# A change to a kernel

A Trainium2 kernel in Tile. Each change is traced through the code before it is run; then its result is given, and at the end why.

## The inputs

From the reference program:

~~~python
D_MODEL = 1024
BATCH = 1
SEQ = 1024
DEPTH = 1
D_MIX = D_MODEL
D_SGU = D_MIX // 2
SGU_GROUPS = 4
SGU_GROUP_DIM = D_SGU // SGU_GROUPS
CHUNK = 128
N_HEADS = 8
HEAD_DIM = (D_MIX - D_SGU) // N_HEADS
N_KV_HEADS = 2
GQA_GROUP = N_HEADS // N_KV_HEADS
ROT_DIM = HEAD_DIM // 4
ROPE_THETA = 500000.0
IDX_HEADS = 8
IDX_DIM = 64
TOPK_MAX = 256
Q_BLOCK = 128
D_FF = 4 * D_MODEL
EPS = 1e-6
COL_SIZES = (D_SGU, D_SGU,
             N_HEADS * HEAD_DIM,
             N_KV_HEADS * HEAD_DIM,
             N_KV_HEADS * HEAD_DIM,
             IDX_HEADS * IDX_DIM,
             IDX_DIM,
             IDX_HEADS)
D_IN = sum(COL_SIZES)
_first_inputs = first_inputs
_narrow_inputs = first_inputs
RWKV_WIDTH = D_MODEL // 2
RWKV_HEAD = 64
RWKV_HEADS = RWKV_WIDTH // RWKV_HEAD
DECAY_LORA = 64
AAA_LORA = 64
GATE_LORA = 128
LNX_EPS = 64e-5
DECAY_SCALE = math.exp(-0.5)
SSM_WIDTH = D_MODEL // 2
SSM_GROUP = 16
SSM_GROUPS = SSM_WIDTH // SSM_GROUP
SSM_STATE = 64
def setup_inputs(seed=0):
    out = dict(first_inputs(seed))
    for name, value in second_inputs(seed + 1).items():
        if name != "x":
            out[name + "_2"] = value
    return out
def setup_inputs(seed=0):
    import zlib
    import numpy as np
    out = dict(_drawn_inputs(seed))
    spreads = {}
    factors = {}
    for name, (base, spread) in spreads.items():
        noise = np.random.default_rng([zlib.crc32(name.encode()), seed]).standard_normal(out[name].shape)
        drawn = base * np.exp(spread * noise) if base else spread * noise
        out[name] = __import__('jax').numpy.asarray(drawn.astype(out[name].dtype))
    for name, factor in factors.items():
        out[name] = (out[name] * factor).astype(out[name].dtype)
    return out
~~~

## The kernel

This version passes the check below. Parts that the changes do not touch are left out, as marked.

~~~python
import math
from contextlib import ExitStack
import concourse.bass as bass
import concourse.tile as tile
from concourse import mybir
F32 = mybir.dt.float32
F32R = mybir.dt.float32r
I32 = mybir.dt.int32
AF = mybir.ActivationFunctionType
OP = mybir.AluOpType
AX = mybir.AxisListType
PSUM = bass.MemoryType.PSUM
DRAM = bass.MemoryType.DRAM
S = 1024
D = 1024
HALF = 512
P = 128
# ... lines 18 to 20 left out
TAKEN = -3.3e38
BETWEEN = -3.2e38
# ... lines 23 to 28 stand in the diff
    def pool(self, name, bufs=1, space=None, st=None):
        st = st or self.ctx
        if space is None:
            return st.enter_context(self.tc.tile_pool(name=name, bufs=bufs))
        return st.enter_context(self.tc.tile_pool(name=name, bufs=bufs, space=space))
# ... lines 34 to 42 stand in the diff
        nc.tensor.matmul(ps, a[0], b[1], start=False, stop=False)
        nc.tensor.matmul(ps, a[1], b[0], start=False, stop=stop)
# ... lines 45 to 52 left out
    def row_rstd(self, x, n):
        ss = self.tiny.tile([P, 1], F32, name="ss")
        junk = self.sm.tile([P, 1040], mybir.dt.bfloat16, name="sm")[:, :n]
        self.nc.scalar.activation(junk, x, AF.Square, accum_out=ss)
        return self.rstd(ss, 1, 1.0 / n, EPS)
    def load_w(self, w, k0, nk, c0, n):
        nc = self.nc
        raw = self.wraw.tile([P, 1024], F32, name="wraw")[:, :nk * n].rearrange("p (k n) -> p k n", n=n)
        nc.sync.dma_start(raw, w[k0 * P:(k0 + nk) * P, c0:c0 + n].rearrange("(k p) n -> p k n", p=P))
        hl = self.whl.tile([P, 2, 1024], F32R, name="whl")[:, :, :nk * n].rearrange("p a (k n) -> p a k n", n=n)
        self.split(hl[:, 0], hl[:, 1], raw)
# ... lines 64 to 78 stand in the diff
        for a in range(2):
            ps = self.mm.tile([P, 512], F32, name="mm")
            for b in range(4):
                nc.tensor.matmul(ps[:, b * P:(b + 1) * P], cols[:, 4 * a + b:4 * a + b + 1].to_broadcast([P, P]),
                                 self.ident, start=True, stop=True)
            nc.scalar.copy(row[:, a * 512:(a + 1) * 512], ps)
        return row
    def token_major(self, w, kt, c0, n, aT):
        pss = [self.mm.tile([P, 512], F32, name="mm") for j in range(4)]
        for k0 in range(0, kt, 2):
            ws = self.load_w(w, k0, 2, c0, n)
            for j in range(4):
                for k in range(2):
                    a = aT[k0 + k]
                    self.mm3(pss[j][:, :n], (a[0][:, j * P:(j + 1) * P], a[1][:, j * P:(j + 1) * P]), ws[k],
                             k0 + k == 0, k0 + k == kt - 1)
        return pss
    def setup(self):
        nc, I = self.nc, self.I
# ... lines 98 to 104 stand in the diff
        self.acc = self.pool("accp", bufs=4)
        self.rowp = self.pool("rowpp", bufs=ROWS)
        self.sm = self.pool("smp", bufs=4)
        self.mm = self.pool("mm", bufs=4, space=PSUM)
        self.tp = self.pool("tp", bufs=4, space=PSUM)
        self.dram = self.pool("scratch", space=DRAM)
        self.mhalf = self.consts.tile([P, 8], F32, name="mhalf")
        nc.vector.memset(self.mhalf, -0.5)
        jp = self.acc.tile([P, P], I32, name="acc")
        nc.gpsimd.iota(jp, pattern=[[1, P]], base=0, channel_multiplier=-1)
        self.ident = self.consts.tile([P, P], F32, name="ident")
        nc.vector.tensor_scalar(self.ident, jp, 0.0, None, op0=OP.is_equal)
        self.ones = self.consts.tile([P, 1], F32, name="ones")
        nc.vector.memset(self.ones, 1.0)
# ... lines 119 to 122 left out
        self.x_d = [d.tile([P, D], F32, name=f"x_d{t}") for t in range(8)]
        self.z_d = [[d.tile([P, n, HALF], F32, name=f"z_d{h}{g}") for g, n in enumerate((4, 4, 4, 2))] for h in range(2)]
        self.u_d = [[d.tile([P, 512], F32, name=f"u_d{k}_{h}") for h in range(2)] for k in range(4)]
        self.gate_d = [[d.tile([P, HALF], F32, name=f"gate_d{f}_{h}") for h in range(2)] for f in range(16)]
        self.y_d = [[d.tile([P, 4, P], F32, name=f"y_d{t}")] for t in range(8)]
        self.y5_d = [[d.tile([P, 512], F32, name=f"y5_d{k}_{h}") for h in range(2)] for k in range(4)]
    def norm_T(self, row, scale, bias=None):
        nc = self.nc
        ts = None
        for jj in range(2):
# ... lines 133 to 139 stand in the diff
            q = slice(jj * 256, jj * 256 + 256)
            for k2 in range(0, 8, 2):
                ps = self.mm.tile([P, 512], F32, name="mm")
                for kk in range(2):
                    for j in range(2):
                        self.transpose(ps[:, kk * 256 + j * P:kk * 256 + (j + 1) * P],
                                       xs[j][:, (k2 + kk) * P:(k2 + kk + 1) * P])
                for kk in range(2):
# ... lines 148 to 157 stand in the diff
        def row(j):
            x = self.rowp.tile([P, D], F32, name="row")
            self.nc.sync.dma_start(x, src(j))
            return x, x
# ... lines 162 to 185 stand in the diff
        posc = tmp.tile([P, 8], F32, name="posc")
        nc.scalar.copy(posc, ps[:, :8])
        ang = tmp.tile([P, 8, 8], F32, name="ang")
        for j in range(8):
            nc.vector.tensor_scalar(ang[:, :, j], posc, float(ROPE[j]), None, op0=OP.mult)
        self.cos = c.tile([P, 8, 8], F32, name="cos")
# ... lines 192 to 216 stand in the diff
        nc, I = self.nc, self.I
        self.wsT = pool.tile([P, 4, P], F32, name="wsT")
        w = self.acc.tile([P, D], F32, name="acc")
        v = w.rearrange("p (a g s) -> p a g s", a=2, g=4)
        nc.sync.dma_start(v[:, 0], I["w_spatial"][0].rearrange("g t s -> t g s"))
        lower = self.sm.tile([P, 520], F32, name="sm")[:, :P]
# ... lines 223 to 225 left out
        nc.vector.tensor_tensor(v[:, 1], v[:, 0], lower[:, None, :].to_broadcast([P, 4, P]), op=OP.mult)
        ps = self.tp.tile([P, 512], F32, name="tp")
# ... lines 228 to 240 stand in the diff
            if name == "u":
                if j % 2 == 0:
                    z = self.acc.tile([P, D], F32, name="acc")
                    self.zu[j], self.zu[j + 1] = z[:, :512], z[:, 512:]
                nc.scalar.activation(self.zu[j], ps, AF.Gelu_apprx_tanh)
            elif name == "v":
                self.sgu(tt, ps, self.zu[j])
            else:
                qk = self.sm.tile([P, 520], F32, name="sm")
                if name == "q":
                    nc.scalar.copy(qk[:, :512], ps)
                    self.rope(tt, qk, 0, 8)
                elif name == "kvq":
                    nc.scalar.copy(qk[:, 0:128], ps[:, 0:128])
                    nc.scalar.copy(qk[:, 128:384], ps[:, 256:512])
                    nc.scalar.copy(qk[:, 384:512], ps[:, 128:256])
                    nc.sync.dma_start(self.v_d[tt], qk[:, 384:512])
                    self.rope(tt, qk, 512, 6)
                else:
                    nc.scalar.copy(qk[:, :320], ps[:, :320])
                    nc.scalar.activation(self.wi[:, tt, :], ps[:, 320:328], AF.Copy, scale=8 ** -0.5)
                    self.rope(tt, qk, 896, 5)
    def rope(self, tt, qk, c0, nh):
# ... lines 264 to 273 left out
        nc.vector.tensor_tensor(x1, x1, a, op=OP.subtract)
        nc.vector.tensor_tensor(x2, x2, c, op=OP.mult)
        nc.vector.tensor_tensor(x2, x2, b, op=OP.add)
        nc.sync.dma_start(self.qk_d[tt][:, c0:c0 + nh * 64], qk[:, :nh * 64])
    def sgu(self, tt, ps, zu):
        nc = self.nc
        zv = self.sm.tile([P, 520], F32, name="sm")[:, :512]
        nc.scalar.activation(zv, ps, AF.Gelu_apprx_tanh)
        sq = self.sm.tile([P, 520], F32, name="sm")[:, :512]
# ... lines 283 to 289 left out
        mp = self.tp.tile([P, 512], F32, name="tp")
# ... lines 291 to 294 left out
        for g in range(4):
            s = slice(g * P, (g + 1) * P)
            nc.vector.scalar_tensor_tensor(ya[:, s], mp[:, s], self.bs[:, g:g + 1], zu[:, s], op0=OP.add, op1=OP.mult)
        nc.vector.tensor_scalar(ya, ya, self.row_rstd(ya, 512), None, op0=OP.mult)
# ... lines 299 to 302 left out
        self.pp = self.pool("pp" + name, 3, st=st)
        self.vp = self.pool("vp" + name, st=st)
    def ki_stack(self, tts):
        nc = self.nc
        for tt in tts:
            src = self.smS.tile([P, 512], F32, name="smS")
# ... lines 309 to 314 left out
            ps = self.tp.tile([P, 512], F32, name="tp")
# ... lines 316 to 318 left out
    def kv_stack(self, tts):
        nc = self.nc
        for tt in tts:
            src = self.smS.tile([P, 512], F32, name="smS")
# ... lines 323 to 331 left out
            ps = self.tp.tile([P, 512], F32, name="tp")
# ... lines 333 to 339 left out
    def q_stack(self, tt, c0):
        nc = self.nc
        src = self.smS.tile([P, 512], F32, name="smS")
# ... lines 343 to 350 left out
            ps = self.tp.tile([P, 512], F32, name="tp")
# ... lines 352 to 355 left out
    def index_score(self, tt):
        nc = self.nc
        n = (tt + 1) * P
        sc = self.score.tile([P, n], F32, name=f"score{tt}")
# ... lines 360 to 367 left out
                    ps = self.tp.tile([P, 512], F32, name="tp")
# ... lines 369 to 383 left out
    def topk(self, tt):
# ... lines 385 to 388 left out
        sc = self.sel[tt]
# ... lines 390 to 394 left out
    def attend(self, tt, ybT):
        nc = self.nc
        n = (tt + 1) * P
        sc = self.sel[tt]
# ... lines 399 to 402 left out
        for hp in range(4):
# ... lines 404 to 411 left out
                    ps = self.tp.tile([P, 512], F32, name="tp")
# ... lines 413 to 426 left out
            o = self.tp.tile([P, 512], F32, name="tp")[:, :256]
            for sb in range(tt + 1):
                ps = self.tp.tile([P, 512], F32, name="tp")[:, :256]
                for g in range(2):
                    self.transpose(ps[:, g * P:(g + 1) * P], ps_[g][:, sb * P:(sb + 1) * P])
                t = self.pT.tile([P, 2, 256], F32R, name="pT")
                nc.scalar.copy(t[:, 0], ps)
                nc.vector.tensor_tensor(t[:, 1], ps, t[:, 0].bitcast(F32), op=OP.subtract)
                nc.tensor.matmul(o, self.vhl[:, sb, kv, :], t[:, 0], start=(sb == 0), stop=False)
                nc.tensor.matmul(o, self.vhl[:, sb, kv, :], t[:, 1], start=False, stop=(sb == tt))
            t = self.smS.tile([P, 512], F32, name="smS")
            nc.scalar.copy(t[0:64, :256], o[64:128, :])
# ... lines 439 to 441 left out
    def mix_out(self, h, ybT):
        nc, w = self.nc, self.I["w_out"][0]
        ya = []
        for j in range(0, 4, 2):
            t = self.rowp.tile([P, D], F32, name="row")
# ... lines 447 to 449 left out
        mT = []
        for k in range(4):
# ... lines 452 to 454 left out
            t = self.hT.tile([P, 2, 512], F32R, name="hT")
            f = self.sm.tile([P, 520], F32, name="sm")[:, :512]
            nc.vector.tensor_scalar(f, ps, self.goa[:, k:k + 1], None, op0=OP.mult)
            self.split(t[:, 0], t[:, 1], f)
            mT.append((t[:, 0], t[:, 1]))
        ps = self.mm.tile([P, 512], F32, name="mm")
        for k in range(4):
            sq = self.sm.tile([P, 520], F32, name="sm")[:, :512]
            nc.scalar.activation(sq, ybT[k], AF.Square)
            for j in range(4):
                nc.tensor.matmul(ps[:, j:j + 1], sq[:, j * P:(j + 1) * P], self.ones, start=(k == 0 and j == 0),
                                 stop=(k == 3), skip_group_check=True)
        ssb = self.tiny.tile([P, 4], F32, name="ss4")
        nc.scalar.copy(ssb, ps[:, :4])
        rb = self.rstd(ssb, 4, 1.0 / 512, EPS)
        pr = self.mm.tile([P, 512], F32, name="mm")
        for j in range(4):
            nc.tensor.matmul(pr[:, j * P:(j + 1) * P], rb[:, j:j + 1].to_broadcast([P, P]), self.ident, start=True,
                             stop=True)
        for k in range(4):
            t = self.hT.tile([P, 2, 512], F32R, name="hT")
            f = self.sm.tile([P, 520], F32, name="sm")[:, :512]
            nc.vector.scalar_tensor_tensor(f, ybT[k], self.gob[:, k:k + 1], pr, op0=OP.mult, op1=OP.mult)
            self.split(t[:, 0], t[:, 1], f)
            mT.append((t[:, 0], t[:, 1]))
        os = self.token_out(w, mT)
        self.residual(h, os, self.G1, lambda tt: self.I["x"][0, tt * P:(tt + 1) * P, :])
        return os
    def token_out(self, w, aT):
        os = []
        for cb in range(2):
            pss = self.token_major(w, 8, cb * 512, 512, aT)
# ... lines 487 to 493 stand in the diff
        G = self.expand(cols)
        for j in range(4):
# ... lines 496 to 503 stand in the diff
        acc = []
        for fb in range(8):
            fT = []
            for b in range(2):
                ws = []
                for k0 in (0, 4):
                    ws += self.load_w(w_up, k0, 4, fb * 512 + b * 256, 256)
                for m in range(2):
                    ps = self.mm.tile([P, 512], F32, name="mm")
                    for k in range(8):
# ... lines 514 to 521 stand in the diff
            for cb in range(2):
                ws = []
                for k0 in (0, 2):
                    ws += self.load_w(w_down, fb * 4 + k0, 2, cb * 512, 512)
                for jj in (0, 2):
                    pss = [self.mm.tile([P, 512], F32, name="mm") for j in range(2)]
                    for ks in ((0, 1, 2), (3,)):
                        for j in range(2):
                            t = slice((jj + j) * P, (jj + j + 1) * P)
                            for k in ks:
                                self.mm3(pss[j], (fT[k][0][:, t], fT[k][1][:, t]), ws[k], k == 0, k == 3)
                    for j in range(2):
# ... lines 534 to 556 stand in the diff
            self.k16 = self.pool("k16", st=at)
# ... lines 558 to 563 left out
            with ExitStack() as st:
                sg = self.pool("sgup", st=st)
                self.ropep = self.pool("ropep", st=st)
                self.sgu_setup(sg)
                self.attn_pools(st, "A", HALF)
                self.zu = {}
                for b in ("qkw", "kvq", "q"):
                    self.proj(0, hA, b)
# ... lines 572 to 581 left out
                    self.attend(tt, ybA)
# ... lines 583 to 599 stand in the diff
                for tt in range(4, 8):
                    self.index_score(tt)
                rows = self.mix_out(0, ybA)
# ... lines 603 to 609 stand in the diff
                with tc.high_priority(tc.cur_priority - p0):
                    self.kv_stack(range(8))
                ybB = [self.ybp.tile([P, HALF], F32, name="ybT") for k in range(4)]
                for tt in range(4, 8):
                    self.topk(tt)
                    with tc.high_priority(tc.cur_priority - p0):
                        self.attend(tt, ybB)
            rows = self.mix_out(1, ybB)
# ... lines 618 to 628 left out
            self.s5(0)
# ... lines 630 to 635 stand in the diff
            for tt in range(4, 8):
                self.rwkv(tt)
# ... lines 638 to 646 stand in the diff
        n = pool.tile(shape, F32, name=name + "n")
        r = pool.tile(shape, F32, name=name + "r")
        big = 1.5 * 2.0 ** 23
# ... lines 650 to 653 left out
        nc.vector.tensor_scalar(n, n, big, None, op0=OP.add)
        nc.vector.tensor_scalar(n, n, -big, None, op0=OP.add)
# ... lines 656 to 659 left out
            nc.vector.tensor_scalar(r, r, 2 * math.pi * turn, None, op0=OP.add)
# ... lines 661 to 672 stand in the diff
        nc, w = self.nc, self.I["w_in_2"][0]
        xT = self.norm_T(self.xrow(h), self.n1)
        for c0 in range(0, 4352, 256):
            ws = []
            for k0 in (0, 4):
                ws += self.load_w(w, k0, 4, c0, 256)
            for m in range(2):
                f = c0 // P + m
                ps = self.mm.tile([P, 512], F32, name="mm")
# ... lines 682 to 714 stand in the diff
        self.wgu = c.tile([P, 512], F32, name="wgu")
# ... lines 716 to 732 left out
        for e in range(2):
            r = slice(64 * e, 64 * e + 64)
            nc.gpsimd.memset(self.blk[r, r], 1.0)
            for kt in range(4):
                nc.gpsimd.memset(self.ind[r, kt, 2 * kt + e:2 * kt + e + 1], 1.0)
        self.eye2 = c.tile([P, 64], F32, name="eye2")
        nc.vector.tensor_copy(self.eye2[0:64], self.ident[0:64, 0:64])
        nc.vector.tensor_copy(self.eye2[64:128], self.ident[64:128, 64:128])
# ... lines 741 to 751 left out
        self.rk = self.pool("rk", st=st)
# ... lines 753 to 756 left out
    def rwkv(self, tt):
        nc = self.nc
        rk, rk2 = self.rk, self.rk2
# ... lines 760 to 762 left out
        def big(name):
# ... lines 764 to 770 left out
        def ps512():
            return self.tp.tile([P, 512], F32, name="tp")
        def k4(t):
            return t.rearrange("p (k t) -> p k t", k=4)
        def bc(col):
            return col[:, :, None].to_broadcast([P, 4, P])
# ... lines 777 to 782 left out
        pw, pa = ps512(), ps512()
        for kt in range(4):
# ... lines 785 to 787 left out
        sg, a = big("sg"), big("a")
        for kt in range(4):
            f = slice(kt * P, kt * P + P)
            nc.scalar.activation(sg[:, kt, :], pw[:, f], AF.Sigmoid, bias=self.w0[:, kt:kt + 1])
        for kt in range(4):
# ... lines 793 to 795 left out
        for kt in range(4):
            V.tensor_tensor_scan(A[:, kt, :], self.reset, sg[:, kt, :], 0.0, op0=OP.mult, op1=OP.add)
        V.tensor_tensor(sg, A, sg, op=OP.subtract)
        nc.scalar.activation(sg, sg, AF.Exp, scale=-C)
# ... lines 800 to 804 left out
        V.tensor_tensor(kk, zk, bc(self.k_k), op=OP.mult)
        nc.scalar.activation(sq, kk, AF.Square)
        pss = ps512()
        for kt in range(4):
# ... lines 809 to 828 left out
        for src, dst in ((PR[:, 0], None), (Bt, TB), (Kt, TK), (zv, TV)):
# ... lines 830 to 869 left out
        pg, pb = ps512(), ps512()
        G1, W = big("G1"), big("W")
        for kt in range(4):
            f = slice(kt * P, kt * P + P)
            nc.tensor.matmul(pg[:, f], self.wgu[:, f], zw[:, 1, :], start=True, stop=True)
        V.tensor_tensor(zr, zr, bc(self.r_k), op=OP.mult)
        V.tensor_tensor(zr, zr, a, op=OP.mult)
        nc.tensor.matmul(pb, self.blk, flat(zr), start=True, stop=True)
        V.tensor_tensor(W, k4(pb), zv, op=OP.mult)
        V.tensor_tensor(W, W, bc(self.lnb), op=OP.add)
        V.tensor_tensor(W, W, k4(pg), op=OP.mult)
        V.tensor_tensor(G1, k4(pg), bc(self.lnw), op=OP.mult)
        T = rk.tile([P, 8, 32], F32, name="T")
        tmp = rk.tile([P, 8, 32], F32, name="Ttmp")
# ... lines 884 to 892 left out
        for b in range(4):
            for cg in range(4):
                src = self.tt_d[tt][32 * cg + 8 * b:32 * cg + 8 * b + 8]
# ... lines 896 to 898 left out
        for hg in range(2):
            hs = slice(4 * hg, 4 * hg + 4)
            p1, p2, p3 = ps512(), ps512(), ps512()
# ... lines 902 to 918 left out
        for c in range(2):
            q = slice(64 * c, 64 * c + 64)
            pf, ph = ps512(), ps512()
# ... lines 922 to 930 left out
        py = [ps512(), ps512()]
# ... lines 932 to 955 left out
        mu = self.tinyS.tile([P, 8], F32, name="mu8")
        V.tensor_reduce(mu, y, axis=AX.X, op=OP.add)
# ... lines 958 to 965 left out
        for kt in range(4):
            self.transpose(po[:, kt * P:kt * P + P], yt[:, kt, :])
        V.tensor_tensor(G1, k4(po), G1, op=OP.mult)
        V.tensor_tensor(G1, G1, W, op=OP.add)
        nc.sync.dma_start(self.y_d[tt][0], G1)
    def s5_setup(self, st):
        nc, I, tc = self.nc, self.I, self.tc
        V, G = nc.vector, nc.gpsimd
# ... lines 974 to 981 left out
            ps = self.tp.tile([P, 512], F32, name="tp")
# ... lines 983 to 986 left out
        rows = p.tile([16, P], F32, name="rows_re")
        nc.sync.dma_start(rows, I["a_re_2"][0].rearrange("(q e) s -> q (e s)", e=2))
        are = tr(rows, "are")
        rows = p.tile([16, P], F32, name="rows_im")
# ... lines 991 to 994 left out
        rows = p.tile([16, 2, 64], F32, name="rows_dt")
# ... lines 996 to 1000 left out
        V.tensor_tensor(t0, dt, are, op=OP.mult)
# ... lines 1002 to 1024 left out
        V.tensor_tensor(t0, are, are, op=OP.mult)
# ... lines 1026 to 1029 left out
        V.tensor_tensor(t0, nr, are, op=OP.mult)
# ... lines 1031 to 1037 left out
        def cmul(xr, xi, br, bi, or_, oi, neg_i=False):
            shape = [P, 16, 16]
# ... lines 1040 to 1063 left out
        for x, n in ((0, "c_re_2"), (1, "c_im_2")):
            for a in range(2):
                src = w.tile([P, 2, 64], F32, name="csrc")
# ... lines 1067 to 1069 left out
                ps = self.tp.tile([P, 512], F32, name="tp")
# ... lines 1071 to 1075 left out
        G.affine_select(ds, ds, pattern=[[0, 32], [-1, 16]], compare_op=OP.is_equal, fill=0.0, base=-112,
                        channel_multiplier=1)
        pse = [self.tp.tile([P, 512], F32, name="tp") for e in range(2)]
# ... lines 1079 to 1091 left out
        big = p.tile([P, 32, P], F32, name="big")
        for s in range(8):
            r0 = (7 - s) * 16
            ps = self.tp.tile([P, 512], F32, name="tp")
# ... lines 1096 to 1098 left out
        IN = p.tile([P, 32, P], F32, name="big")
        Ef = E.rearrange("p q x s -> p (q x) s")
        for a in range(8):
            ps = self.tp.tile([P, 512], F32, name="tp")
# ... lines 1103 to 1115 left out
    def s5_u(self, kt, h):
        u = self.s5p.tile([P, 8, 64], F32, name="u2")
        src = self.u_d[kt][h].rearrange("(g c) (s n) -> s c g n", c=16, s=8)
# ... lines 1119 to 1121 left out
    def s5(self, h):
# ... lines 1123 to 1129 left out
        for kt in range(4):
            u = self.s5_u(kt, h)
            IN = self.s5p.tile([P, 4, 2, P], F32, name="in5")
            nc.sync.dma_start(IN, self.in_d[:, 4 * kt:4 * kt + 4])
            ps = self.tp.tile([P, 512], F32, name="tp").rearrange("p (x q n) -> p x q n", x=2, q=4)
# ... lines 1135 to 1139 left out
            for x in range(2):
                nc.scalar.copy(X[:, x, 4 * kt:4 * kt + 4, 1:65], ps[:, x])
# ... lines 1142 to 1147 left out
        if h == 0:
            self.s5last = self.consts.tile([P, 2, 16], F32, name="s5last")
            V.tensor_copy(self.s5last, X[:, :, :, 64])
        for kt in range(4):
            u = self.s5_u(kt, h)
            TO = self.s5p.tile([P, 8, P], F32, name="to5")
            nc.sync.dma_start(TO, self.toep_d[:, 8 * kt:8 * kt + 8])
            OU = self.s5p.tile([P, 4, 2, P], F32, name="in5")
            nc.sync.dma_start(OU, self.out_d[:, 4 * kt:4 * kt + 4])
            pse = [self.tp.tile([P, 512], F32, name="tp") for e in range(2)]
            for g in range(8):
# ... lines 1159 to 1161 left out
                for x in range(2):
                    nc.tensor.matmul(o, OU[r, q, x, :], X[r, x, 4 * kt + q, 0:64], start=False, stop=(x == 1))
# ... lines 1164 to 1166 left out
            nc.sync.dma_start(self.y5_d[kt][h], y.rearrange("p g n -> p (g n)"))
    def merge(self, h):
        nc, I = self.nc, self.I
        y5 = []
        for k in range(4):
            f = self.sm.tile([P, 520], F32, name="sm")[:, :512]
            f3 = f.rearrange("p (s n) -> p s n", s=8)
            src = self.y5_d[k][h].rearrange("(s c) (g n) -> g c s n", s=8, g=8)
            for g in range(8):
                nc.sync.dma_start(f3[16 * g:16 * g + 16], src[g])
            t = self.hT.tile([P, 2, 512], F32R, name="hT")
            fp = f.rearrange("p (s n) -> p n s", s=8)
            t4 = t.rearrange("p a (n s) -> p a n s", s=8)
            nc.scalar.copy(t4[:, 0], fp)
            nc.gpsimd.tensor_tensor(t4[:, 1], fp, t4[:, 0].bitcast(F32), op=OP.subtract)
            y5.append((t[:, 0], t[:, 1]))
        sb = []
        for db in range(4):
            wa = self.load_w(I["w_glu_2"][0], 0, 4, db * 256, 256)
            wb = self.load_w(I["w_glu_2"][0], 0, 4, D + db * 256, 256)
            for m in range(2):
                d = db * 2 + m
                ms = slice(m * P, m * P + P)
                pa, pb = (self.mm.tile([P, 512], F32, name="mm") for _ in range(2))
                for ps, ws in ((pb, wb), (pa, wa)):
                    for k in range(4):
                        self.mm3(ps, (ws[k][0][:, ms], ws[k][1][:, ms]), y5[k], k == 0, k == 3)
# ... lines 1194 to 1205 stand in the diff
            for j in range(4):
                nc.sync.dma_start(f[:, j * P:j * P + P], self.y_d[4 * h + j][0][:, k, :])
            self.split(yr[k][:, 0], yr[k][:, 1], f)
        yr = [(t[:, 0], t[:, 1]) for t in yr]
        mT = []
        for db in range(4):
            wp = self.load_w(I["w_rwkv_proj_2"][0], 0, 4, db * 256, 256)
            for m in range(2):
                d = db * 2 + m
                ms = slice(m * P, m * P + P)
                pp = self.mm.tile([P, 512], F32, name="mm")
                for k in range(4):
# ... lines 1218 to 1247 stand in the diff
        K = Kernel(ctx, tc, I, out)
        K.setup()
        K.run()
def kernel(**inputs):
# ... lines 1252 to 1256 left out
    I = {k: nc.dram_tensor(k, v.shape, mybir.dt.from_np(v.dtype), kind="ExternalInput").ap() for k, v in arrays.items()}
    out = nc.dram_tensor("out_0_dram", (1, S, D), F32, kind="ExternalOutput").ap()
# ... lines 1259 to 1262 left out
~~~

## The check

Each version is built for the chip and then run in the instruction-level simulator with its race detector on. The run must end, and the outputs must be finite and agree with the reference within bounds. A version can fail by a data race, a semaphore race, a deadlock, NaN or inf, wrong values, a read of memory that it has not written, or a refusal by the build. The simulator fills memory that was never written with NaN and refuses most reads of bytes that still belong to an earlier tile. Tile gives a tile its slot at its first write; tiles of one tag take their slots in the order in which the code first writes them, while other ready work may be reordered; a deadlock over slots is found when the kernel is built. The race detector takes semaphore waits and drains, with what follows from them, as order. Queue order serves between TensorE's matmuls and transposes, except in the row-tile case below; on another engine it does not order a compute instruction's write after an earlier compute instruction's read, whatever the distance. It also counts as data races, when nothing orders them, two engines on one PSUM bank and 32-partition quadrant, reads included; two matmuls from different row tiles of one tiling mode into one bank and quadrant; and two Pool instructions in which different Q7 cores both read or both write the same 16 partitions, the cores being counted from each operand's start partition. A wait on an engine's compute instruction covers its earlier compute instructions. Most reads of SBUF or PSUM bytes last written under another tensor's name are refused, padding included.

## Change 1, to the kernel above

~~~diff
--- before.py
+++ after.py
@@ -23,6 +23,7 @@
 MASKED = -1.0e30
 WRAW = 3
 ROWS = 2
+URGENT = 1000000
 class Kernel:
     def __init__(self, ctx, tc, I, out):
         self.ctx, self.tc, self.nc, self.I, self.out = ctx, tc, tc.nc, I, out
@@ -34,9 +35,12 @@
     def bcast_rows(self, dst, src_row, n):
         ap = bass.AP(tensor=src_row.tensor, offset=src_row.offset, ap=[[0, P], [1, n]])
         self.nc.sync.dma_start(dst, ap)
+    def urgent(self):
+        return self.tc.high_priority(URGENT)
     def split(self, hi, lo, src):
-        self.nc.scalar.copy(hi, src)
-        self.nc.gpsimd.tensor_tensor(lo, src, hi.bitcast(F32), op=OP.subtract)
+        with self.urgent():
+            self.nc.scalar.copy(hi, src)
+            self.nc.gpsimd.tensor_tensor(lo, src, hi.bitcast(F32), op=OP.subtract)
     def mm3(self, ps, a, b, start, stop):
         nc = self.nc
         nc.tensor.matmul(ps, a[0], b[0], start=start, stop=False)
@@ -64,15 +68,23 @@
         return [(hl[:, 0, k, :], hl[:, 1, k, :]) for k in range(nk)]
     def transpose(self, out, in_):
         self.nc.tensor.transpose(out, in_, self.ident)
-    def load_cols(self, row, n, name, pool=None):
-        nc = self.nc
-        t = self.src.tile([16, P], F32, name="colsrc")[:n]
-        nc.sync.dma_start(t, row.rearrange("(n p) -> n p", p=P))
+    def stage_cols(self, pool, name, rows):
+        nc = self.nc
+        t = pool.tile([P, P], F32, name="stage")
+        r = 0
+        for key, row in rows:
+            n = row.shape[0] // P
+            nc.sync.dma_start(t[r:r + n], row.rearrange("(n p) -> n p", p=P))
+            r += n
         ps = self.tp.tile([P, 512], F32, name="tp")
-        nc.tensor.transpose(ps[:, :n], t, self.ident[:n, :n])
-        c = (pool or self.consts).tile([P, n], F32, name=name)
-        nc.scalar.copy(c, ps[:, :n])
-        return c
+        nc.tensor.transpose(ps[:, :r], t[:r], self.ident[:r, :r])
+        c = self.consts.tile([P, r], F32, name=name)
+        nc.scalar.copy(c, ps[:, :r])
+        r = 0
+        for key, row in rows:
+            n = row.shape[0] // P
+            self.col[key] = c[:, r:r + n]
+            r += n
     def expand(self, cols):
         nc = self.nc
         row = self.rowp.tile([P, D], F32, name="row")
@@ -98,7 +110,6 @@
         self.consts = self.pool("consts")
         self.tiny = self.pool("tiny", bufs=4)
         self.tinyS = self.pool("tinyS", bufs=4)
-        self.src = self.pool("srcp")
         self.wraw = self.pool("wrawp", bufs=WRAW)
         self.whl = self.pool("whlp", bufs=4)
         self.hT = self.pool("hTp", bufs=12)
@@ -133,7 +144,8 @@
             xs = []
             for j in (2 * jj, 2 * jj + 1):
                 x, s = row(j)
-                nc.vector.tensor_scalar(s, x, self.row_rstd(x, D), None, op0=OP.mult)
+                with self.urgent():
+                    nc.vector.tensor_scalar(s, x, self.row_rstd(x, D), None, op0=OP.mult)
                 xs.append(s)
             if ts is None:
                 ts = [self.hT.tile([P, 2, 512], F32R, name="hT") for kt in range(8)]
@@ -148,10 +160,11 @@
                     kt = k2 + kk
                     p, f = ps[:, kk * 256:kk * 256 + 256], self.sm.tile([P, 520], F32, name="sm")[:, :256]
                     sc = scale[:, kt:kt + 1]
-                    if bias is None:
-                        nc.vector.tensor_scalar(f, p, sc, None, op0=OP.mult)
-                    else:
-                        nc.vector.tensor_scalar(f, p, sc, bias[:, kt:kt + 1], op0=OP.mult, op1=OP.add)
+                    with self.urgent():
+                        if bias is None:
+                            nc.vector.tensor_scalar(f, p, sc, None, op0=OP.mult)
+                        else:
+                            nc.vector.tensor_scalar(f, p, sc, bias[:, kt:kt + 1], op0=OP.mult, op1=OP.add)
                     self.split(ts[kt][:, 0, q], ts[kt][:, 1, q], f)
         return [(t[:, 0], t[:, 1]) for t in ts]
     def rows_of(self, src):
@@ -162,24 +175,29 @@
         return row
     def rows_in(self, tiles):
         return lambda j: (tiles[j], self.rowp.tile([P, D], F32, name="row"))
-    def cond_setup(self):
+    def cols_setup(self, pool):
         nc, I = self.nc, self.I
-        c = self.consts
-        t = self.src.tile([16, P], F32, name="colsrc")[:8]
-        nc.sync.dma_start(t, I["c"][0].rearrange("(n p) -> n p", p=P))
-        sg = self.src.tile([16, P], F32, name="csig")[:8]
-        nc.scalar.activation(sg, t, AF.Sigmoid)
-        nc.vector.tensor_tensor(sg, sg, t, op=OP.mult)
-        ps = self.tp.tile([P, 512], F32, name="tp")
-        nc.tensor.transpose(ps[:, :8], sg, self.ident[:8, :8])
-        self.cact = c.tile([P, 8], F32, name="cact")
-        nc.scalar.copy(self.cact, ps[:, :8])
+        self.col = {}
+        self.stage_cols(pool, "cols1", [
+            ("c", I["c"][0]), ("ada", I["b_ada"][0]), ("s1", I["g_pre_mix"][0]), ("G1", I["g_post_mix"][0]),
+            ("s2", I["g_pre_ffn"][0]), ("G2", I["g_post_ffn"][0]), ("goa", I["g_out_sgu"][0]),
+            ("gob", I["g_out_attn"][0]), ("bs", I["b_spatial"][0].rearrange("g t -> (g t)")),
+            ("n1", I["norm1_g_2"][0]), ("n2", I["norm2_g_2"][0]), ("nf", I["norm_f_g_2"])])
+        self.stage_cols(pool, "cols2", [
+            ("mu", I["mu_shift_2"][0]), ("bglu", I["b_glu_2"][0]), ("w0", I["w0_2"][0]), ("a0", I["a0_2"][0]),
+            ("k_k", I["k_k_2"][0]), ("k_a", I["k_a_2"][0]), ("r_k", I["r_k_2"][0].rearrange("h n -> (h n)")),
+            ("lnw", I["lnx_w_2"][0]), ("lnb", I["lnx_b_2"][0])])
+        for key in ("goa", "gob", "bs", "n1", "n2", "nf", "mu", "bglu", "w0", "a0", "k_k", "k_a", "r_k", "lnw", "lnb"):
+            setattr(self, key, self.col[key])
+        self.cact = self.consts.tile([P, 8], F32, name="cact")
+        nc.scalar.activation(self.cact, self.col["c"], AF.Sigmoid)
+        nc.vector.tensor_tensor(self.cact, self.cact, self.col["c"], op=OP.mult)
     def rope_setup(self, tmp):
         nc, I = self.nc, self.I
         c = self.consts
         pi = tmp.tile([8, P], I32, name="posi")
         nc.sync.dma_start(pi, I["positions"][0].rearrange("(n p) -> n p", p=P))
-        pf = self.src.tile([16, P], F32, name="csig")[:8]
+        pf = tmp.tile([8, P], F32, name="posf")
         nc.vector.tensor_copy(pf, pi)
         ps = self.tp.tile([P, 512], F32, name="tp")
         nc.tensor.transpose(ps[:, :8], pf, self.ident[:8, :8])
@@ -192,25 +210,24 @@
         self.sin = c.tile([P, 8, 8], F32, name="sin")
         self.sincos(self.sin, ang, 0.0, tmp, "rs")
         self.sincos(self.cos, ang, 0.25, tmp, "rs")
-    def ada_cols(self, j, pool=None):
+    def ada_cols(self, j, pool):
         nc, w = self.nc, self.I["w_ada"][0]
-        b = self.load_cols(self.I["b_ada"][0, j * D:(j + 1) * D], 8, f"ada{j}")
-        for cb in range(2):
-            ps = self.tp.tile([P, 512], F32, name="tp")
-            for k0 in range(0, 8, 2):
-                raw = (pool or self.wraw).tile([P, 1024], F32, name="wraw").rearrange("p (k n) -> p k n", n=512)
-                c0 = j * D + cb * 512
-                nc.sync.dma_start(raw, w[k0 * P:(k0 + 2) * P, c0:c0 + 512].rearrange("(k p) n -> p k n", p=P))
-                for k in range(2):
-                    for m in range(4):
-                        nc.tensor.matmul(ps[:, m:m + 1], raw[:, k, m * P:(m + 1) * P],
-                                         self.cact[:, k0 + k:k0 + k + 1], start=(k0 + k == 0 and m == 0),
-                                         stop=(k0 + k == 7), skip_group_check=True)
-            d = b[:, cb * 4:cb * 4 + 4]
-            nc.vector.tensor_tensor(d, ps[:, :4], d, op=OP.add)
+        acc = pool.tile([P, D], F32, name=f"ada{j % 2}")
+        for k in range(8):
+            raw = self.adap.tile([P, D], F32, name="adaw")
+            nc.sync.dma_start(raw, w[k * P:(k + 1) * P, j * D:(j + 1) * D])
+            if k == 0:
+                nc.vector.tensor_scalar(acc, raw, self.cact[:, 0:1], None, op0=OP.mult)
+            else:
+                nc.vector.scalar_tensor_tensor(acc, raw, self.cact[:, k:k + 1], acc, op0=OP.mult, op1=OP.add)
+        ps = self.tp.tile([P, 512], F32, name="tp")
+        for m in range(8):
+            nc.tensor.matmul(ps[:, m:m + 1], acc[:, m * P:(m + 1) * P], self.ones, start=True, stop=True)
+        b = self.col["ada"][:, 8 * j:8 * j + 8]
+        nc.vector.tensor_tensor(b, ps[:, :8], b, op=OP.add)
         return b
-    def mod_cols(self, gain, m, name, add):
-        g = self.load_cols(gain, 8, name)
+    def mod_cols(self, name, m, add):
+        g = self.col[name]
         self.nc.vector.scalar_tensor_tensor(g, m, add, g, op0=OP.add, op1=OP.mult)
         return g
     def sgu_setup(self, pool):
@@ -228,13 +245,16 @@
         for g in range(4):
             self.transpose(ps[:, g * P:(g + 1) * P], v[:, 1, g, :])
         nc.scalar.copy(self.wsT.rearrange("p g s -> p (g s)"), ps)
-        self.bs = self.load_cols(I["b_spatial"][0].rearrange("g t -> (g t)"), 4, "bs")
         self.gv = pool.tile([P, 512], F32, name="gv")
         self.bcast_rows(self.gv, I["g_sgu_v"][0], 512)
     def proj(self, h, xn, name):
         nc, w = self.nc, self.I["w_in"][0]
         c0, n = {"u": (0, 512), "v": (512, 512), "q": (1024, 512), "kvq": (1536, 512), "qkw": (2048, 328)}[name]
         pss = self.token_major(w, 8, c0, n, xn)
+        with self.urgent():
+            self.proj_out(h, name, pss)
+    def proj_out(self, h, name, pss):
+        nc = self.nc
         for j in range(4):
             tt = 4 * h + j
             ps = pss[j]
@@ -487,7 +507,8 @@
             for j in range(4):
                 if cb == 0:
                     os.append(self.acc.tile([P, D], F32, name="acc"))
-                self.nc.scalar.copy(os[j][:, cb * 512:cb * 512 + 512], pss[j])
+                with self.urgent():
+                    self.nc.scalar.copy(os[j][:, cb * 512:cb * 512 + 512], pss[j])
         return os
     def residual(self, h, os, cols, src):
         nc = self.nc
@@ -496,8 +517,9 @@
             o = os[j]
             x = self.rowp.tile([P, D], F32, name="row")
             nc.sync.dma_start(x, src(4 * h + j))
-            nc.vector.scalar_tensor_tensor(o, o, self.row_rstd(o, D), G, op0=OP.mult, op1=OP.mult)
-            nc.vector.tensor_tensor(o, x, o, op=OP.add)
+            with self.urgent():
+                nc.vector.scalar_tensor_tensor(o, o, self.row_rstd(o, D), G, op0=OP.mult, op1=OP.mult)
+                nc.vector.tensor_tensor(o, x, o, op=OP.add)
             nc.sync.dma_start(self.x_d[4 * h + j], o)
     def ffn(self, hT, w_up, w_down):
         nc = self.nc
@@ -514,8 +536,9 @@
                         a = (ws[k][0][:, m * P:(m + 1) * P], ws[k][1][:, m * P:(m + 1) * P])
                         self.mm3(ps, a, hT[k], k == 0, k == 7)
                     r = self.sm.tile([P, 520], F32, name="sm")[:, :512]
-                    nc.scalar.activation(r, ps, AF.Relu)
-                    nc.vector.scalar_tensor_tensor(r, ps, 0.0, r, op0=OP.max, op1=OP.mult)
+                    with self.urgent():
+                        nc.scalar.activation(r, ps, AF.Relu)
+                        nc.vector.scalar_tensor_tensor(r, ps, 0.0, r, op0=OP.max, op1=OP.mult)
                     t = self.hT.tile([P, 2, 512], F32R, name="hT")
                     self.split(t[:, 0], t[:, 1], r)
                     fT.append((t[:, 0], t[:, 1]))
@@ -534,23 +557,32 @@
                         if fb == 0 and cb == 0:
                             acc.append(self.acc.tile([P, D], F32, name="acc"))
                         d = acc[jj + j][:, cb * 512:cb * 512 + 512]
-                        if fb == 0:
-                            nc.scalar.copy(d, pss[j])
-                        else:
-                            nc.vector.tensor_tensor(d, pss[j], d, op=OP.add)
+                        with self.urgent():
+                            if fb == 0:
+                                nc.scalar.copy(d, pss[j])
+                            else:
+                                nc.vector.tensor_tensor(d, pss[j], d, op=OP.add)
         return acc
     def xrow(self, h):
         return self.rows_of(lambda j: self.x_d[4 * h + j])
     def run(self):
         nc, I, tc = self.nc, self.I, self.tc
-        self.cond_setup()
         with ExitStack() as st:
-            big = self.pool("ada0", 16, st=st)
-            sc1 = self.ada_cols(1, big)
-            sh1 = self.ada_cols(0, big)
-            self.s1 = self.mod_cols(I["g_pre_mix"][0], sc1, "s1", 1.0)
-            self.rope_setup(self.pool("ropet", st=st))
-        hA = self.norm_T(self.rows_of(lambda j: I["x"][0, j * P:(j + 1) * P, :]), self.s1, sh1)
+            tmp = self.pool("early", st=st)
+            self.adap = self.pool("adap", 14, st=st)
+            self.cols_setup(tmp)
+            sc1 = self.ada_cols(1, tmp)
+            sh1 = self.ada_cols(0, tmp)
+            self.s1 = self.mod_cols("s1", sc1, 1.0)
+            self.rope_setup(tmp)
+            hA = self.norm_T(self.rows_of(lambda j: I["x"][0, j * P:(j + 1) * P, :]), self.s1, sh1)
+            p1 = tc.cur_priority
+            tc.cur_priority += 2000
+            self.G1 = self.mod_cols("G1", self.ada_cols(2, tmp), 0.0)
+            sh2 = self.ada_cols(3, tmp)
+            self.s2 = self.mod_cols("s2", self.ada_cols(4, tmp), 1.0)
+            self.G2 = self.mod_cols("G2", self.ada_cols(5, tmp), 0.0)
+            tc.cur_priority = p1
         self.wi = self.consts.tile([P, 8, 8], F32, name="wi")
         self.sel = {}
         with ExitStack() as at:
@@ -583,17 +615,8 @@
                 for b in ("u", "v"):
                     self.proj(0, hA, b)
                 hB = self.norm_T(self.rows_of(lambda j: I["x"][0, (4 + j) * P:(5 + j) * P, :]), self.s1, sh1)
-                for i, b in enumerate(("qkw", "kvq", "q", "u", "v")):
+                for b in ("qkw", "kvq", "q", "u", "v"):
                     self.proj(1, hB, b)
-                    if i == 0:
-                        self.G1 = self.mod_cols(I["g_post_mix"][0], self.ada_cols(2), "G1", 0.0)
-                    elif i == 1:
-                        sc2 = self.ada_cols(4)
-                        self.s2 = self.mod_cols(I["g_pre_ffn"][0], sc2, "s2", 1.0)
-                    elif i == 2:
-                        sh2 = self.ada_cols(3)
-                self.goa = self.load_cols(I["g_out_sgu"][0], 4, "goa")
-                self.gob = self.load_cols(I["g_out_attn"][0], 4, "gob")
                 self.ki_stack(range(4, 8))
             with ExitStack() as st:
                 self.attn_pools(st, "B", S)
@@ -603,7 +626,6 @@
                 hT = self.norm_T(self.rows_in(rows), self.s2, sh2)
                 p0 = tc.cur_priority
                 acc = self.ffn(hT, I["w_ff1"][0], I["w_ff2"][0])
-                self.G2 = self.mod_cols(I["g_post_ffn"][0], self.ada_cols(5), "G2", 0.0)
                 self.residual(0, acc, self.G2, lambda tt: self.x_d[tt])
                 self.kT = self.k16.tile([P, 4, S], F32R, name="k16")
                 self.vhl = self.vp.tile([P, 8, 2, P], F32R, name="vhl")
@@ -630,6 +652,7 @@
         hT = self.norm_T(self.rows_in(rows), self.s2, sh2)
         acc = self.ffn(hT, I["w_ff1"][0], I["w_ff2"][0])
         self.residual(1, acc, self.G2, lambda tt: self.x_d[tt])
+        mT = self.merge(0)
         self.in2(1)
         with ExitStack() as st:
             self.rwkv_pools(st)
@@ -638,9 +661,14 @@
         with ExitStack() as st:
             self.s5_pools(st)
             self.s5(1)
-        for h in range(2):
-            self.merge(h)
-            self.tail(h)
+        hA, _ = self.second_out(0, mT)
+        first = self.hT, self.acc
+        self.hT, self.acc = self.pool("hT2", 12), self.pool("acc2", 4)
+        second = self.hT, self.acc
+        hB, _ = self.second_out(1, self.merge(1))
+        for h, x, sets in ((0, hA, first), (1, hB, second)):
+            self.hT, self.acc = sets
+            self.final(h, self.ffn(x, I["w_ff_up_2"][0], I["w_ff_down_2"][0]))
     def sincos(self, dst, ang, turn, pool, name):
         nc = self.nc
         shape = list(ang.shape)
@@ -661,12 +689,7 @@
         nc.vector.tensor_scalar(r, r, 3.1415925, -3.1415925, op0=OP.min, op1=OP.max)
         nc.scalar.activation(dst, r, AF.Sin)
     def block2_setup(self):
-        nc, I = self.nc, self.I
-        self.n1 = self.load_cols(I["norm1_g_2"][0], 8, "n1")
-        self.n2 = self.load_cols(I["norm2_g_2"][0], 8, "n2")
-        self.nf = self.load_cols(I["norm_f_g_2"], 8, "nf")
-        self.mu = self.load_cols(I["mu_shift_2"][0], 14, "mu")
-        self.bglu = self.load_cols(I["b_glu_2"][0], 16, "bglu")
+        nc = self.nc
         self.carry = self.consts.tile([P, 14], F32, name="carry")
         nc.vector.memset(self.carry, 0.0)
     def in2(self, h):
@@ -682,33 +705,30 @@
                 for k in range(8):
                     a = (ws[k][0][:, m * P:(m + 1) * P], ws[k][1][:, m * P:(m + 1) * P])
                     self.mm3(ps, a, xT[k], k == 0, k == 7)
-                z = self.sm.tile([P, 520], F32, name="sm")
-                if f < 14:
-                    zz = self.sm.tile([P, 520], F32, name="sm")[:, :512]
-                    nc.vector.tensor_copy(z[:, 0:1], self.carry[:, f:f + 1])
-                    nc.scalar.copy(z[:, 1:513], ps)
-                    nc.vector.tensor_copy(self.carry[:, f:f + 1], z[:, 512:513])
-                    nc.vector.tensor_tensor(zz, z[:, 0:512], ps, op=OP.subtract)
-                    nc.vector.scalar_tensor_tensor(zz, zz, self.mu[:, f:f + 1], ps, op0=OP.mult, op1=OP.add)
-                    nc.sync.dma_start(self.z_d[h][f // 4][:, f % 4, :], zz)
-                elif f < 18:
-                    nc.scalar.copy(z[:, :512].rearrange("p (s n) -> p s n", s=8),
-                                   ps.rearrange("p (n s) -> p s n", s=8))
-                    nc.sync.dma_start(self.u_d[f - 14][h], z[:, :512])
-                else:
-                    nc.scalar.activation(z[:, :512], ps, AF.Sigmoid)
-                    nc.sync.dma_start(self.gate_d[f - 18][h], z[:, :512])
+                with self.urgent():
+                    self.in2_out(h, f, ps)
+    def in2_out(self, h, f, ps):
+        nc = self.nc
+        z = self.sm.tile([P, 520], F32, name="sm")
+        if f < 14:
+            zz = self.sm.tile([P, 520], F32, name="sm")[:, :512]
+            nc.vector.tensor_copy(z[:, 0:1], self.carry[:, f:f + 1])
+            nc.scalar.copy(z[:, 1:513], ps)
+            nc.vector.tensor_copy(self.carry[:, f:f + 1], z[:, 512:513])
+            nc.vector.tensor_tensor(zz, z[:, 0:512], ps, op=OP.subtract)
+            nc.vector.scalar_tensor_tensor(zz, zz, self.mu[:, f:f + 1], ps, op0=OP.mult, op1=OP.add)
+            nc.sync.dma_start(self.z_d[h][f // 4][:, f % 4, :], zz)
+        elif f < 18:
+            nc.scalar.copy(z[:, :512].rearrange("p (s n) -> p s n", s=8),
+                           ps.rearrange("p (n s) -> p s n", s=8))
+            nc.sync.dma_start(self.u_d[f - 14][h], z[:, :512])
+        else:
+            nc.scalar.activation(z[:, :512], ps, AF.Sigmoid)
+            nc.sync.dma_start(self.gate_d[f - 18][h], z[:, :512])
     def rwkv_setup(self):
         nc, I = self.nc, self.I
         c = self.rkc = self.pool("rkc")
         self.stp = self.pool("stp", 2)
-        self.w0 = self.load_cols(I["w0_2"][0], 4, "w0", c)
-        self.a0 = self.load_cols(I["a0_2"][0], 4, "a0", c)
-        self.k_k = self.load_cols(I["k_k_2"][0], 4, "k_k", c)
-        self.k_a = self.load_cols(I["k_a_2"][0], 4, "k_a", c)
-        self.r_k = self.load_cols(I["r_k_2"][0].rearrange("h n -> (h n)"), 4, "r_k", c)
-        self.lnw = self.load_cols(I["lnx_w_2"][0], 4, "lnw", c)
-        self.lnb = self.load_cols(I["lnx_b_2"][0], 4, "lnb", c)
         self.lora = c.tile([P, 512], F32, name="lora")
         nc.sync.dma_start(self.lora[0:64], I["w_decay_up_2"][0])
         nc.sync.dma_start(self.lora[64:128], I["w_aaa_up_2"][0])
@@ -1194,12 +1214,13 @@
                 gb = self.sm.tile([P, 520], F32, name="sm")[:, :512]
                 nc.sync.dma_start(gb, self.gate_d[8 + d][h])
                 s = self.sm.tile([P, 520], F32, name="sm")[:, :512]
-                nc.scalar.activation(s, pb, AF.Sigmoid, bias=self.bglu[:, 8 + d:9 + d])
                 if m == 0:
                     o = self.acc.tile([P, D], F32, name="acc")
                     sb += [o[:, :512], o[:, 512:]]
-                nc.vector.scalar_tensor_tensor(s, pa, self.bglu[:, d:d + 1], s, op0=OP.add, op1=OP.mult)
-                nc.vector.tensor_tensor(sb[d], s, gb, op=OP.mult)
+                with self.urgent():
+                    nc.scalar.activation(s, pb, AF.Sigmoid, bias=self.bglu[:, 8 + d:9 + d])
+                    nc.vector.scalar_tensor_tensor(s, pa, self.bglu[:, d:d + 1], s, op0=OP.add, op1=OP.mult)
+                    nc.vector.tensor_tensor(sb[d], s, gb, op=OP.mult)
         yr = [self.hT.tile([P, 2, 512], F32R, name="hT") for k in range(4)]
         for k in range(4):
             f = self.sm.tile([P, 520], F32, name="sm")[:, :512]
@@ -1218,30 +1239,34 @@
                     self.mm3(pp, (wp[k][0][:, ms], wp[k][1][:, ms]), yr[k], k == 0, k == 3)
                 ga = self.sm.tile([P, 520], F32, name="sm")[:, :512]
                 nc.sync.dma_start(ga, self.gate_d[d][h])
-                nc.vector.tensor_tensor(ga, pp, ga, op=OP.mult)
-                nc.vector.tensor_tensor(ga, ga, sb[d], op=OP.add)
+                with self.urgent():
+                    nc.vector.tensor_tensor(ga, pp, ga, op=OP.mult)
+                    nc.vector.tensor_tensor(ga, ga, sb[d], op=OP.add)
                 t = self.hT.tile([P, 2, 512], F32R, name="hT")
                 self.split(t[:, 0], t[:, 1], ga)
                 mT.append((t[:, 0], t[:, 1]))
-        self.mT = mT
-    def tail(self, h):
-        nc, I = self.nc, self.I
-        os = self.token_out(I["w_out_2"][0], self.mT)
+        return mT
+    def second_out(self, h, mT):
+        nc = self.nc
+        os = self.token_out(self.I["w_out_2"][0], mT)
         for j in range(4):
             x = self.rowp.tile([P, D], F32, name="row")
             nc.sync.dma_start(x, self.x_d[4 * h + j])
-            nc.vector.tensor_tensor(os[j], x, os[j], op=OP.add)
+            with self.urgent():
+                nc.vector.tensor_tensor(os[j], x, os[j], op=OP.add)
             nc.sync.dma_start(self.x_d[4 * h + j], os[j])
-        hT = self.norm_T(self.rows_in(os), self.n2)
-        acc = self.ffn(hT, I["w_ff_up_2"][0], I["w_ff_down_2"][0])
+        return self.norm_T(self.rows_in(os), self.n2), os
+    def final(self, h, acc):
+        nc = self.nc
         G = self.expand(self.nf)
         for j in range(4):
             tt = 4 * h + j
             x = self.rowp.tile([P, D], F32, name="row")
             nc.sync.dma_start(x, self.x_d[tt])
             o = acc[j]
-            nc.vector.tensor_tensor(o, x, o, op=OP.add)
-            nc.vector.scalar_tensor_tensor(o, o, self.row_rstd(o, D), G, op0=OP.mult, op1=OP.mult)
+            with self.urgent():
+                nc.vector.tensor_tensor(o, x, o, op=OP.add)
+                nc.vector.scalar_tensor_tensor(o, o, self.row_rstd(o, D), G, op0=OP.mult, op1=OP.mult)
             nc.sync.dma_start(self.out[0, tt * P:(tt + 1) * P, :], o)
 def body(tc, I, out):
     with ExitStack() as ctx:
~~~

### Trace

1. The diff, hunk by hunk.
   - `URGENT` and `urgent()` wrap `split`, the norm scaling, the `proj` output, the `token_out` copies, `residual`, the `ffn` evacuations, `in2_out`, `merge`, the add in `second_out` and `final`.
   - `load_cols` becomes `stage_cols`, with tag `stage` (one slot), one `tp` bank and the const tiles `cols1` and `cols2`. The pool `srcp` goes.
   - `cond_setup` becomes `cols_setup`. `posf` moves to `tmp`.
   - `ada_cols` uses pool `adap` (14 slots), tags `ada0`/`ada1`, VectorE multiply-adds and a ones-matmul. `mod_cols` works in place on `self.col`.
   - `run` issues all six ada blocks early, the last four at `cur_priority += 2000`.
   - `mT = self.merge(0)` moves ahead of `self.in2(1)`.
   - The tail is split into `second_out` and `final`, with pools `hT2` (12) and `acc2` (4).

2. Does `urgent()` move data past a dependence? It changes only priority. Tile still tracks each read and write, and tiles of one tag are still first written in code order. `proj_out` and `in2_out` allocate `sm` tiles inside the block, in their old order. Nothing is lost here.

3. Do the staged rows fit 128 partitions? For `cols1`: c 8, ada 48 (6 × 1024 / 128), s1, G1, s2 and G2 32, goa, gob and bs 12, n1, n2 and nf 24. The sum is 124. For `cols2`: mu 14, bglu 16 and seven of 4, which is 58. `t[:r]` reads exactly the rows the DMAs wrote, and `c` is [P, r]. The second `stage` tile waits for the first transpose to release the slot. The operands fit.

4. Is each new column name written before it is read? The `setattr` loop covers goa, gob, bs, n1, n2, nf, mu, bglu, w0, a0, k_k, k_a, r_k, lnw and lnb. `self.s1`, `self.G1`, `self.s2` and `self.G2` come from `mod_cols`. `cact` is the sigmoid of the c columns, then multiplied by c, as before but after the transpose. `posf` is written by `tensor_copy` before its transpose. All names have writers.

5. Is the new ada product the same sum? `acc[p, n]` gathers `raw_k[p, n] * cact[p, k]` for k = 0..7. `matmul(ps[:, m:m+1], acc[:, m*P:(m+1)*P], self.ones)` then sums over p, giving output row n on partition n - 128m. Each of the eight matmuls has `start=True`. The Trainium skill's PSUM page says `first_mm` clears bits and not data, so columns written earlier in the bank survive. For j = 1 the slice is `8:16`, matching b_ada[1024:2048]. The values hold.

6. Does the delayed ada work form a cycle? For j = 2..5 the tags are ada0, ada1, ada0, ada1, each reused only after the eight matmuls read it. Needs are `adap` slots, `cact`, `ones` and `tp`, none of them later work. Later `tp` tiles queue behind these, which costs time only. `norm_T` uses `mm`. There is no loop.

7. Now the moved `merge(0)`. The `hT` tag has 12 slots: `self.hT = self.pool("hTp", bufs=12)`. In `merge`, y5 takes four (slots 0–3), yr four (4–7) and mT eight. mT[0..3] take 8–11. mT[4..7] need y5's slots, and y5 is last read by the `pa`/`pb` matmuls, which precede. So `merge(0)` completes with mT in 8–11 and 0–3, and yr's slots 4–7 free after the last `pp` matmuls.

8. What reads mT? Previously `tail(h)` came directly after `merge(h)`, so `token_out` drained it before any other `hT` tile. Now the only reader is `hA, _ = self.second_out(0, mT)`, placed after `in2(1)`, the second rwkv pass and `s5(1)`. All eight tiles stay live through `in2(1)`.

9. `in2(1)` starts with `xT = self.norm_T(self.xrow(h), self.n1)`, which makes `ts = [self.hT.tile(...) for kt in range(8)]`. Slots go at first write, the `split` of kt = 0, 1, 2 and so on. ts[0..3] take the four slots of yr. At k2 = 4, kk = 0, ts[4] finds 8 (mT) + 4 (ts) = 12 occupied. ts[0..3] are read until the last in2 matmul, c0 = 4096, so they cannot free first. ts[4] must wait for mT[0].

10. Could the scheduler bring `second_out(0, mT)` forward instead? Its `token_major` writes four `mm` tiles. That tag has four slots, and its tiles are first written in code order. Ahead of them stand the `mm` tiles of `in2(1)`: those of `norm_T`, then 34 tiles `ps`. The first `ps` group accumulates over k = 0..7 with `xT[k]`, so it needs ts[4..7]. The same order holds for `wraw` and `whl` inside `load_w`. So ts[4] waits for mT's release, the release waits for `token_out`, `token_out` waits for in2's `mm` tiles, and those wait for ts[4]. The loop is closed, and `urgent()` priorities cannot break a slot order.

11. Could another pool be bound to `self.hT` by then? The printed hunk runs `residual(1, ...)`, `mT = self.merge(0)`, `self.in2(1)` without a gap. The rebindings shown, `self.hT, self.acc = self.pool("hT2", 12), ...` and `self.hT, self.acc = sets`, are placed after `second_out(0, mT)`. Lines 618 to 628 are partly left out, but the diff does not change them, and `first = self.hT, self.acc` treats the current pool as the original.

12. Remaining places. In the tail, hA holds 8 of `hTp` while `merge(1)`, `second_out` and hB use `hT2`. Each `ffn` needs 8 + 4 = 12, which fits. The `os` tiles are stored to `x_d` and normed before release. `hT2` and `acc2` add 48 + 16 = 64 KiB per partition; the full total cannot be formed from printed lines, as rkc and other constants are left out.

13. Weighing: columns, ada sums and priorities hold. The `hT` shortage in `in2(1)`, 16 live tiles for 12 slots, is met on every schedule. A space refusal from `hT2` is only possible. The forecast is a slot deadlock, found at build.

Verdict before the run: it deadlocks (chance of passing: 4 in 100).

### Result

The version deadlocked.

~~~text
DeadlockException: Deadlock detected!
Tile T_19240 (needed by I-19242, InstTensorCopy from kernel.py::904) is waiting for a slot of tag 'T' (without tag= or offset=, a tile's tag is its name) of pool 'rk' (bufs=1); all of that tag's slots are held by T_18762.
Tile whl_17500 (needed by I-17501, InstTensorCopy from kernel.py::42) is waiting for a slot of tag 'whl' (without tag= or offset=, a tile's tag is its name) of pool 'whlp' (bufs=4); all of that tag's slots are held by whl_17348, whl_17353, whl_17424, whl_17429.
Tile hT_17218 (needed by I-17255, InstTensorCopy from kernel.py::42) is waiting for a slot of tag 'hT' (without tag= or offset=, a tile's tag is its name) of pool 'hTp' (bufs=12); all of that tag's slots are held by hT_17036, hT_17056, hT_17081, hT_17101, hT_17126, hT_17146, hT_17171, hT_17191, hT_17214, hT_17215, hT_17216, hT_17217.
Tile wraw_17579 (needed by I-17580, InstDMACopy from kernel.py::65) is waiting for a slot of tag 'wraw' (without tag= or offset=, a tile's tag is its name) of pool 'wrawp' (bufs=3); all of that tag's slots are held by wraw_17498, wraw_17503, wraw_17574.
Tile row_21263 (needed by I-21264, InstDMACopy from kernel.py::1254) is waiting for a slot of tag 'row' (without tag= or offset=, a tile's tag is its name) of pool 'rowpp' (bufs=2); all of that tag's slots are held by row_17274, row_17284.
Tile sm_17277 (needed by I-17278, InstActivation from kernel.py::60) is waiting for a slot of tag 'sm' (without tag= or offset=, a tile's tag is its name) of pool 'smp' (bufs=4); all of that tag's slots are held by sm_17253, sm_17257, sm_17266, sm_17270.
If the tiles on a line above must be live at the same time, raise bufs= for their tag or give some of them another tag.
  line 1284, in kernel: with tile.TileContext(nc) as tc:
~~~

## Trying a fix

Steps 9 and 10 found it. hT_17218 is ts[4]; the twelve holders are mT's eight tiles, hT_17036 to hT_17191, and ts[0..3], hT_17214 to hT_17217. A repair must start mT after xT's last read, so merge(0) follows in2(1), needing no further SBUF.

~~~diff
--- before.py
+++ after.py
@@ -653,6 +653,6 @@
         acc = self.ffn(hT, I["w_ff1"][0], I["w_ff2"][0])
         self.residual(1, acc, self.G2, lambda tt: self.x_d[tt])
+        self.in2(1)
         mT = self.merge(0)
-        self.in2(1)
         with ExitStack() as st:
             self.rwkv_pools(st)
~~~

in2(1) now holds at most eight hT tiles, and its last matmuls release them before merge(0) needs its slots. mT then stays live over rwkv and s5(1), whose printed lines take no hT tile; second_out(0, mT) drains it next. merge(0) still precedes the second recurrence in code. The remaining risks are the 64 KiB of hT2 and acc2 with partly unprinted constants, and a race hidden behind the deadlock. Chance of passing: 80 in 100.

The patched version passed the check.

The run confirms that the loop is gone and that `hT2` and `acc2` fit; it was not run on a chip. The patch cures the fault for the check. It gives up `merge(0)` ahead of `in2(1)`, the part of the change at fault. The cause's "A repair must start mT after xT's last read" is too strong: reading mT in `token_out` before `in2(1)` would also free the slots. No other printed place needs mending.

## Why change 1 failed

Tiles of one tag are first written in code order, so a waiting tile may not depend on a reader whose own tiles queue, under their tags, behind tiles that need the waiting one; the order of first writes comes from the check's text. The base ran `merge(h)` and `tail(h)` back to back, so mT was read before another `hT` user. The message's `whl`, `wraw`, `row`, `sm` and `T` waits likely follow from this loop.

On a chip. The build stops while the instructions are being ordered, so no program exists and nothing reaches a chip.

The trace in hindsight. The forecast was right, and by the real cause. Steps 9 and 10 decided it, and they hold. So do the recounts: 124 and 58 staged rows, 34 `ps` tiles, 16 live tiles for 12 slots, 48 + 16 = 64 KiB for the new pools. Step 10 led with `mm`, while the message lists `whl` and `wraw`, which the step also named. Step 11 calls lines 618 to 628 partly left out, though none of them is printed; the holders fit its reading of them. The possible space refusal of steps 12 and 13 is settled: the patched version keeps `hT2` and `acc2` and builds.

To carry over. When a producer is moved ahead of another phase while its consumer stays behind it, add the tiles held across to the peak of that phase under the same tag. Then check whether the consumer's own tags queue behind the phase's tiles.
